# A change to a kernel

A Trainium2 kernel in Tile. Each change is traced through the code before it is run; then its result is given, and at the end why.

## The inputs

From the reference program:

~~~python
D_MODEL = 1024
BATCH = 1
SEQ = 256
DEPTH = 1
D_MIX = D_MODEL
D_CONV = D_MIX // 2
D_RET = D_MIX - D_CONV
N_RET_HEADS = 4
RET_HEAD_DIM = D_RET // N_RET_HEADS
CONV_WIDTH = 31
CHUNK = 128
D_FF = ((8 * D_MODEL // 3 + 255) // 256) * 256
D_PLE = 256
ROPE_BASE = 10000.0
EPS = 1e-6
D_IN = 2 * D_CONV + 4 * D_RET
DEPTH_2 = 2
GRID_W = 64
CTX_LEN = 256
N_MIXERS = 2
HEAD_DIM = 64
DA_HEADS = D_MODEL // (2 * HEAD_DIM)
NA_HEADS = D_MODEL // HEAD_DIM
NA_WIN_ROWS = 8
NA_WIN_COLS = 16
D_FF_2 = ((8 * D_MODEL + 3 * 256 - 1) // (3 * 256)) * 256
ROPE_THETA = 10000.0
Q_BLOCK = 128
_drawn_inputs = setup_inputs
def setup_inputs(seed=0):
    out = dict(first_inputs(seed))
    for name, value in second_inputs(seed + 1).items():
        if name != "x":
            out[name + "_2"] = value
    return out
def setup_inputs(seed=0):
    import zlib
    import numpy as np
    out = dict(_drawn_inputs(seed))
    spreads = {}
    factors = {'mix_pre_norm': 4.377,
     'conv_dw_b': 4.599,
     'conv_ln_w': 8.0,
     'conv_ln_b': 8.0,
     'mix_post_norm': 7.416,
     'ffn_pre_norm': 7.502,
     'ffn_post_norm': 8.0,
     'ple_post_norm': 8.0,
     'ada_b_2': 4.408,
     'norm_mix_2': 8.0,
     'norm_ffn_2': 5.067,
     'da_lambda_q1_2': 7.526,
     'da_lambda_k1_2': 8.0,
     'da_subln_2': 8.0,
     'na_rpb_2': 200.0,
     'norm_final_2': 23.274}
    for name, (base, spread) in spreads.items():
        noise = np.random.default_rng([zlib.crc32(name.encode()), seed]).standard_normal(out[name].shape)
        drawn = base * np.exp(spread * noise) if base else spread * noise
        out[name] = __import__('jax').numpy.asarray(drawn.astype(out[name].dtype))
    for name, factor in factors.items():
        out[name] = (out[name] * factor).astype(out[name].dtype)
    return out
~~~

## The kernel

This version passes the check below. Parts that the changes do not touch are left out, as marked.

~~~python
from contextlib import ExitStack, nullcontext
import concourse.bass as bass
import concourse.tile as tile
from concourse import mybir
from concourse._compat import with_exitstack
F32 = mybir.dt.float32
F32R = mybir.dt.float32r
AF = mybir.ActivationFunctionType
ALU = mybir.AluOpType
AX = mybir.AxisListType
PSUM = bass.MemoryType.PSUM
P = 128
D = 1024
KD = D // P
T = 256
FF = 2816
KF = FF // P
KH = KF // 2
NCONV = 31
EPS = 1e-6
ADA1 = 2
LAST = 5
DVE_TAPS = 31, 0, 0, 0
U4_ACT = 2
SB_AT = 1
XCAT = 2
FILLS = 6, 1, 5, 3, 1, 12, 1, 5, 99
WO_AT = {1: (0,), 2: (1, 2), 3: (3,), 4: (4,), 5: (5,), 6: (6,), 7: (7,)}
WIDE2 = 4
LAM_INIT = 0.2
NEG = -1.0e30
V_MIXPRE, V_MIXPOST, V_FFNPRE, V_FFNPOST, V_PLEPOST = 0, 8, 16, 24, 32
V_NMIX, V_NFFN, V_FINAL = 40, 56, 72
V_ADAB = 80
V_DWB, V_LNW, V_LNB, V_SUBLN, V_DWW = 176, 180, 184, 188, 189
V_MASK = V_DWW + 128
V_DWT = V_MASK + 32
V_ALL = V_DWT + 4 * NCONV
C_ID, C_AC, C_AS = 0, 128, 384
C_ALL = 640
R_C, R_S, R_DEC = 0, 256, 512
R_ALL = 512 + 1024
def f32(ap):
    return ap.bitcast(F32)
@with_exitstack
def body(ctx, tc, a):
    nc = tc.nc
    pe, act, dve, pool = nc.tensor, nc.scalar, nc.vector, nc.gpsimd
    const = ctx.enter_context(tc.tile_pool(name="const", bufs=1))
    resp = ctx.enter_context(tc.tile_pool(name="res", bufs=1))
    actp = ctx.enter_context(tc.tile_pool(name="act", bufs=1))
    wp = ctx.enter_context(tc.tile_pool(name="w", bufs=3))
    tmp = ctx.enter_context(tc.tile_pool(name="tmp", bufs=1))
    small = ctx.enter_context(tc.tile_pool(name="small", bufs=8))
    pmm = ctx.enter_context(tc.tile_pool(name="pmm", bufs=3, space=PSUM))
    pss = ctx.enter_context(tc.tile_pool(name="pss", bufs=2, space=PSUM))
    pst = ctx.enter_context(tc.tile_pool(name="pst", bufs=2, space=PSUM))
    pso = ctx.enter_context(tc.tile_pool(name="pso", bufs=1, space=PSUM))
    def bank(pool_, tag):
        return pool_.tile([P, 512], F32, tag=tag, name=tag)
    RINGS = {"x": 16, "q": 12, "pt": 4, "o": 8}
    def slot(ring, dt=F32):
        return actp.tile([P, 512], dt, tag=ring, name=ring, bufs=RINGS[ring])
    def ring(i):
        return "q" if i < 10 else "pt" if i < 14 else "o"
    def tmp1(tag="t1", bufs=4):
        return tmp.tile([P, 256], F32, tag=tag, name=tag, bufs=bufs)
    def tmp2(tag="t2", bufs=3):
        return tmp.tile([P, 512], F32, tag=tag, name=tag, bufs=bufs)
    h = [resp.tile([P, T], F32, name=f"h{k}") for k in range(KD)]
    hc2 = [resp.tile([P, 2 * T], F32, name=f"hc{k}") for k in range(KD // 2)]
    hc = [hc2[k // 2][:, (k % 2) * T:(k % 2 + 1) * T] for k in range(KD)]
    vec = const.tile([P, V_ALL], F32, name="vec")
    tab = const.tile([P, C_ALL], F32, name="tab")
    act.dma_start(out=vec[:, :8], in_=a["vec"][:, :8])
    act.dma_start(out=h[0], in_=a["x"][:, 0, :])
    ident = tab[:, C_ID:C_ID + P]
    ones = const.tile([P, P], F32, name="ones")
    dve.memset(ones, 1.0)
    first = small.tile([P, 1], F32, tag="first", name="first", bufs=1)
    act.activation(first, ones[:, 0:1], AF.Silu)
    def col(base, k=0):
        return vec[:, base + k:base + k + 1]
    last_load, last_conv = [None], [None, None]
    def load(src, n, tag="raw", bufs=4, after=None):
        raw = wp.tile([P, 1024], F32, tag=tag, name=tag, bufs=bufs)
        with tc.issue_after(after) if after is not None else nullcontext():
            dma = nc.sync.dma_start(out=raw[:, :n], in_=src)
        last_load[0] = dma.ins
        return raw
    def weights(src, sizes, raws=()):
        out, s = [], 0
        for n in sizes:
            hi = wp.tile([P, 1024], F32R, tag="hi", name="hi", bufs=5)
            lo = wp.tile([P, 1024], F32R, tag="lo", name="lo", bufs=5)
            raw = raws[len(out)] if raws else load(src[:, s:s + n], n)
            last_conv[:] = [act.copy(hi[:, :n], raw[:, :n]).ins,
                            dve.tensor_tensor(lo[:, :n], raw[:, :n], f32(hi[:, :n]), op=ALU.subtract).ins]
            out.append((hi, lo))
            s += n
        return out
    def per_k(parts, counts, cols):
        return [tuple(t[:, k * cols:(k + 1) * cols] for t in part) for part, n in zip(parts, counts) for k in range(n)]
    def w_blocks(src, raws=()):
        return [per_k([part], [KD], P) for part in weights(src, (1024, 1024), raws)]
    def w_wide(src):
        return per_k(weights(src, (1024, 1024)), (4, 4), T)
    def split(src, hi, lo):
        act.copy(hi, src)
        return dve.tensor_tensor(lo, src, f32(hi), op=ALU.subtract)
    def split_scaled(src, c, hi, lo):
        act.activation(hi, src, AF.Copy, scale=c)
        return dve.scalar_tensor_tensor(out=lo, in0=src, scalar=c, in1=f32(hi), op0=ALU.mult, op1=ALU.subtract)
    last_mm = [None]
    last_exp = [None]
    def both_free(mm):
        if last_exp[0] is not None:
            tc.add_manual_dep(mm.ins, last_exp[0].name, mybir.DependencyInfo(
                mybir.DependencyClass.NoSync, mybir.DependencyReason.DATA), reason="both banks")
    def mm3(out, w, xs, first=True, last=True):
        n = len(xs)
        for k in range(n):
            (wh, wl), (xh, xl) = w[k], xs[k]
            pe.matmul(out, wh, xh, start=first and k == 0, stop=False)
            pe.matmul(out, wh, xl, start=False, stop=False)
            last_mm[0] = pe.matmul(out, wl, xh, start=False, stop=last and k == n - 1).ins
    def mm3_wide(out, w, xs, first=True, last=True):
        n = len(xs)
        for k in range(n):
            (wh, wl), x = w[k], xs[k]
            end = last and k == n - 1
            if end:
                pe.matmul(out[:, :T], wl, x[:, :T], start=False, stop=False)
            last_mm[0] = pe.matmul(out, wh, x, start=first and k == 0, stop=end).ins
            if not end:
                last_mm[0] = pe.matmul(out[:, :T], wl, x[:, :T], start=False, stop=False).ins
    def halves(ps):
        t = tmp1()
        dve.tensor_reduce(out=t, in_=ps.rearrange("p (j t) -> p t j", j=2), axis=AX.X, op=ALU.add)
        return t
    def mm3_tok(out, w, xs, ts_, first=True, last=True):
        n = len(xs)
        for k in range(n):
            (wh, wl), (xh, xl) = w[k], xs[k]
            pe.matmul(out, xh[:, ts_], wh, start=first and k == 0, stop=False)
            pe.matmul(out, xh[:, ts_], wl, start=False, stop=False)
            last_mm[0] = pe.matmul(out, xl[:, ts_], wh, start=False, stop=last and k == n - 1).ins
    CS = (slice(0, P), slice(P, 2 * P))
    def behind(ins):
        return tc.issue_after(ins) if ins is not None else nullcontext()
    def part(xs, v):
        return [(xh[:, v * T:(v + 1) * T], xl[:, v * T:(v + 1) * T]) for xh, xl in xs]
    mhalf = const.tile([P, 4], F32, name="mhalf")
    dve.memset(mhalf, -0.5)
    def inv_sqrt(out, src, scale):
        n = out.shape[-1]
        dve.tensor_scalar(out=out, in0=src, scalar1=scale, scalar2=EPS, op0=ALU.mult, op1=ALU.add)
        pool.tensor_tensor(out, out, mhalf[:, :n], op=ALU.pow)
    class Stat:
        def __init__(self, n, of=1024):
            self.n, self.of, self.acc, self.left = n, of, None, of // P
        def add(self, src):
            n = self.n
            self.left -= 1
            if self.acc is None:
                self.acc = tmp1("acc", 3)
                act.activation(self.acc[:, :n], src, AF.Square)
                return
            sq = tmp1("sq", 2)
            self.last_sq = act.activation(sq[:, :n], src, AF.Square).ins
            if self.left:
                self.last_add = dve.tensor_tensor(self.acc[:, :n], self.acc[:, :n], sq[:, :n], op=ALU.add).ins
            else:
                self.last = sq
        def rstd(self, r=None, columns=False, keep=True, fill=None):
            nt = self.n // P
            ps = bank(pst, "t")
            for src in (self.acc, self.last):
                for t in range(nt):
                    mm = pe.matmul(ps[:, t:t + 1], src[:, t * P:(t + 1) * P], ones[:, 0:1],
                                   start=src is self.acc and t == 0, stop=src is self.last and t == nt - 1)
            if fill:
                fill[0](mm.ins)
            v = small.tile([P, 4], F32, tag="rv", name="rv", bufs=4)
            inv_sqrt(v[:, :nt], ps[:, :nt], 1.0 / self.of)
            pb = bank(pst, "t")
            for t in range(nt):
                mm = pe.matmul(pb[:, t * P:(t + 1) * P], v[:, t:t + 1].to_broadcast([P, P]), ident, start=True, stop=True)
            if fill:
                fill[1](mm.ins)
            if not keep:
                return pb
            if r is None:
                r = tmp1("rstd", 3)
            act.copy(r[:, :self.n], pb[:, :self.n])
            return (r, v) if columns else r
    sb = const.tile([P, 2, D], F32, name="sb")
    mod = [const.tile([P, 6, KD, 2], F32, name=f"mod{i}") for i in range(2)]
    def ada_finish(i, comp, t0, t1, src):
        m = mod[i][:, comp, t0:t1]
        b0 = V_ADAB + i * 48 + comp * 8
        dve.tensor_tensor(m, src, vec[:, b0 + t0:b0 + t1].unsqueeze(2).to_broadcast([P, t1 - t0, 2]), op=ALU.add)
        if comp in (1, 4):
            w0 = (V_NMIX if comp == 1 else V_NFFN) + i * 8
            dve.scalar_tensor_tensor(
                out=m, in0=m, scalar=1.0, in1=vec[:, w0 + t0:w0 + t1].unsqueeze(2).to_broadcast([P, t1 - t0, 2]),
                op0=ALU.add, op1=ALU.mult)
    def ada_dve(i, comp, after, tiles=range(KD), acc=None):
        if acc is None:
            acc = small.tile([P, KD, 2], F32, tag="adacc", name="adacc", bufs=2)
        for n in tiles:
            raw = load(a["ada"][(i * 6 + comp) * KD + n], 1024, "adaw", 2, after[0])
            for v in range(2):
                junk = tmp.tile([P, D], F32, tag="junk", name="junk", bufs=1)
                with tc.issue_after(after[1]):
                    dve.scalar_tensor_tensor(
                        out=junk, in0=raw, scalar=1.0, in1=sb[:, v], op0=ALU.mult, op1=ALU.mult, accum_out=acc[:, n, v:v + 1])
        if tiles[-1] < KD - 1:
            return acc
        ada_finish(i, comp, 0, KD, acc)
    def mcol(i, comp, k, v):
        return mod[i][:, comp, k, v:v + 1]
    ps = bank(pmm, "mm")
    xs = []
    for ks in ((0,), (1,), (2, 3), (4, 5), (6, 7)):
        raw = load(a["w_in"][0][:, ks[0] * T:(ks[-1] + 1) * T], len(ks) * T)
        for k in ks:
            if k:
                nc.sync.dma_start(out=h[k], in_=a["x"][:, k, :])
        (w,) = weights(None, (len(ks) * T,), [raw])
        for k in ks:
# ... lines 232 to 234 left out
            for j in range(2):
                c0 = (k - ks[0]) * T + j * P
                mm3(ps[:, j * T:(j + 1) * T], [tuple(z[:, c0:c0 + P] for z in w)], xs[-1:], k + j == 0, k == KD - 1 and j == 1)
    nc.sync.dma_start(out=vec[:, 8:], in_=a["vec"][:, 8:])
    def in_products(i):
        w = w_blocks(a["w_in"][i])
        ps = bank(pso, "o") if i == 3 else bank(pmm, "mm")
        for j in range(2):
            mm3(ps[:, j * T:(j + 1) * T], w[j], xs)
        return ps
    def times_r(ps):
        t = tmp2()
        dve.tensor_tensor(t.rearrange("p (j t) -> p j t", j=2), ps.rearrange("p (j t) -> p j t", j=2),
                          rx[:, :T].unsqueeze(1).to_broadcast([P, 2, T]), op=ALU.mult)
        return t
    PAD = NCONV - 1
    nc.sync.dma_start(out=tab, in_=a["tab"])
    st = Stat(T)
    with tc.issue_after(last_conv[0]), tc.issue_after(last_conv[1]):
        for k in range(KD):
            st.add(h[k])
# ... lines 256 to 259 left out
    for c in range(4):
        if c:
            ps = in_products(c)
        conv_pin = last_conv[1]
        gu = times_r(ps)
        sg = tmp1()
# ... lines 266 to 271 left out
        if nd < NCONV:
            cw = [slot("x") for _ in range(2)]
            with tc.issue_after(conv_pin):
                for i in range(nd // 16, 2):
                    d0 = V_DWW + c * 32 + i * 16
# ... lines 277 to 304 left out
    dve.tensor_tensor(sm, sm, conv_y[3], op=ALU.add)
    pm = bank(pst, "t")
    pe.matmul(pm[:, :T], ones, sm, start=True, stop=True)
    st = Stat(T, 512)
    for c in range(4):
        dve.scalar_tensor_tensor(out=conv_y[c], in0=pm[:, :T], scalar=-1.0 / 512, in1=conv_y[c], op0=ALU.mult, op1=ALU.add)
        st.add(conv_y[c])
    r = st.rstd(keep=False)
    for c in range(4):
        t = tmp1()
        dve.tensor_tensor(t, conv_y[c], r[:, :T], op=ALU.mult)
        act.activation(t, t, AF.Silu, scale=col(V_LNW, c), bias=col(V_LNB, c))
        s = slot("x", F32R)
        split(t, s[:, :T], s[:, T:])
        ys[c] = (s[:, :T], s[:, T:])
    rtab = [slot("pt") for _ in range(3)]
    with tc.issue_after(last_load[0]):
        for i in range(3):
            nc.sync.dma_start(out=rtab[i], in_=a["rtab"][:, i * 512:(i + 1) * 512])
    for o in (R_C, R_S):
        dve.tensor_tensor(rtab[0][:, o:o + T], rtab[0][:, o:o + T], rx[:, :T], op=ALU.mult)
    qk = []
    for hh in range(4):
        ps = in_products(4 + hh)
        if hh == SB_AT:
            with tc.issue_after(last_load[0]):
                nc.sync.dma_start(out=sb, in_=a["sb"])
            for v in range(2):
                act.activation(sb[:, v], sb[:, v], AF.Silu)
        sw = tmp2()
        act.copy(sw[0:64], ps[64:128])
        act.copy(sw[64:128], ps[0:64])
        s = slot("q")
        s3, p3, w3 = (z.rearrange("p (j t) -> p j t", j=2) for z in (s, ps, sw))
        rc = rtab[0][:, R_C:R_C + T].unsqueeze(1).to_broadcast([P, 2, T])
        rs = rtab[0][:, R_S:R_S + T].unsqueeze(1).to_broadcast([P, 2, T])
        dve.tensor_tensor(s3, p3, rc, op=ALU.mult)
        dve.tensor_tensor(w3, w3, rs, op=ALU.mult)
        dve.tensor_tensor(s, s, sw, op=ALU.add)
        qk.append(s)
    vt = [slot("q") for _ in range(2)]
    for c in range(2):
        w = w_wide(a["w_in"][8 + c])
        ps = bank(pmm, "mm")
        for j in range(2):
            mm3_tok(ps[:, j * T:(j + 1) * T], w, xs, CS[j])
        for j in range(2):
            act.activation(vt[j][:, c * T:(c + 1) * T], ps[:, j * T:(j + 1) * T], AF.Copy, scale=rcol[:, j:j + 1])
    with tc.issue_after(last_load[0]):
        for k in range(KD):
            nc.sync.dma_start(out=hc[k], in_=a["ctx"][:, k, :])
    pt = slot("x")
    nc.sync.dma_start(out=pt, in_=a["p"])
    ph, pl = slot("x", F32R), slot("x", F32R)
    split(pt, ph, pl)
    outs = []
    for hh in range(4):
        q, k = qk[hh][:, :T], qk[hh][:, T:]
        dec = rtab[1 + hh // 2][:, (hh % 2) * T:(hh % 2 + 1) * T]
        ps = bank(pss, "s")
        pe.matmul(ps[:, :T], k[:, :P], q, start=True, stop=True)
        pe.matmul(ps[:, T:T + P], k[:, P:], q[:, P:], start=True, stop=True)
        pT = tmp2()
        dve.tensor_tensor(pT[:, :T], ps[:, :T], dec, op=ALU.mult)
        dve.tensor_tensor(pT[:, T:T + P], ps[:, T:T + P], dec[:, :P], op=ALU.mult)
        i = hh % 2
        if i == 0:
            po2 = bank(pst, "t")
            o2 = slot("pt") if hh else slot("x")
        po, o = (z[:, i * T:(i + 1) * T] for z in (po2, o2))
        hs = slice(hh * P, (hh + 1) * P)
        pe.matmul(po[:, :P], pT[:, :P], vt[0][:, hs], start=True, stop=True)
        pe.matmul(po[:, P:T], pT[:, P:T], vt[0][:, hs], start=True, stop=False)
        pe.matmul(po[:, P:T], pT[:, T:T + P], vt[1][:, hs], start=False, stop=True)
        outs.append(o)
        if i == 0:
            continue
        v = small.tile([P, 4], F32, tag="rv", name="rv", bufs=4)
        for t in range(4):
            act.activation(o2[:, t * P:(t + 1) * P], po2[:, t * P:(t + 1) * P], AF.Square, accum_out=v[:, t:t + 1])
        inv_sqrt(v, v, 1.0 / 128)
        for t in range(4):
            act.activation(o2[:, t * P:(t + 1) * P], po2[:, t * P:(t + 1) * P], AF.Copy, scale=v[:, t:t + 1])
    gs = [slot("o") for _ in range(2)]
    for c in range(2):
        act.activation(gs[c], times_r(in_products(10 + c)), AF.Silu)
    in_ret = last_load[0], last_conv[1]
    w_pp = per_k(weights(a["w_pp"], (1024, 1024)), (8, 8), P)
    for hh in range(4):
        pt = bank(pst, "t")
        for t in range(2):
            pe.transpose(pt[:, t * P:(t + 1) * P], outs[hh][:, t * P:(t + 1) * P], ident)
        y = tmp1()
        dve.tensor_tensor(y, pt[:, :T], gs[hh // 2][:, (hh % 2) * T:(hh % 2 + 1) * T], op=ALU.mult)
        s = slot("x", F32R)
        split(y, s[:, :T], s[:, T:])
        ys[4 + hh] = (s[:, :T], s[:, T:])
    def post_norm(blocks, stat, ring, pre=None, fill=None):
        r = stat.rstd(keep=False, fill=fill)
        xs, st, done = [], Stat(T), []
        for k in range(KD):
            t = tmp1()
            with tc.issue_after(done[-2]) if k > 1 else nullcontext():
                dve.tensor_tensor(t, blocks[k], r[:, :T], op=ALU.mult)
            op = dve.tensor_tensor(h[k], h[k], t, op=ALU.add)
            s = slot(ring, F32R)
            if pre is None:
                op = split(h[k], s[:, :T], s[:, T:])
            else:
                op = split_scaled(h[k], col(pre, k), s[:, :T], s[:, T:])
                st.add(h[k])
            done.append(op.ins)
            xs.append((s[:, :T], s[:, T:]))
        return xs, st
    def out_proj(name, xs, base):
        st = Stat(T)
        blocks = []
        for c in range(4):
            w = w_blocks(a[name][c])
            ps = bank(pmm, "mm")
            s = slot("q")
            for j in range(2):
                o = ps[:, j * T:(j + 1) * T]
                mm3(o, w[j], xs)
            for j in range(2):
                st.add(ps[:, j * T:(j + 1) * T])
            for j in range(2):
                act.activation(s[:, j * T:(j + 1) * T], ps[:, j * T:(j + 1) * T], AF.Copy, scale=col(base, 2 * c + j))
                blocks.append(s[:, j * T:(j + 1) * T])
        return blocks, st
    px = [(ph[:, k * T:(k + 1) * T], pl[:, k * T:(k + 1) * T]) for k in range(2)]
    pp = []
    def pp_piece(ins):
        c = len(pp)
        ps = bank(pss, "s")
        with behind(ins):
            for j in range(2):
                n = 2 * c + j
                mm3(ps[:, j * T:(j + 1) * T], w_pp[2 * n:2 * n + 2], px)
        s = slot("pt")
        act.activation(s, ps, AF.Copy, scale=0.5)
        pp.append(s)
    blocks, st = out_proj("w_out", ys, V_MIXPOST)
    pp_piece(last_mm[0])
    xs, st_x = post_norm(blocks, st, "x", V_FFNPRE, (pp_piece, lambda ins: [pp_piece(ins) for _ in range(2)]))
    with tc.issue_after(st.last_sq), tc.issue_after(st.last_add):
        w_next = [w_blocks(a["ffn1"][j]) for j in range(2)]
    st = st_x
    rx = st.rstd()
    stc = Stat(T)
    for k in range(KD):
        stc.add(hc[k])
    rc_ = stc.rstd()
    fs = []
    for j in range(KF):
        w = w_next[j] if j < 2 else w_blocks(a["ffn1"][j])
        ps = bank(pmm, "mm")
        for i in range(2):
            mm3(ps[:, i * T:(i + 1) * T], w[i], xs)
        gu = tmp2()
        op = dve.tensor_tensor(
            gu.rearrange("p (j t) -> p j t", j=2), ps.rearrange("p (j t) -> p j t", j=2),
            rx[:, :T].unsqueeze(1).to_broadcast([P, 2, T]), op=ALU.mult)
        if j == 1:
            in_ffn = last_load[0], op.ins
        sg = tmp1()
        act.activation(sg, gu[:, :T], AF.Silu)
        dve.tensor_tensor(sg, sg, gu[:, T:], op=ALU.mult)
        s = slot("x" if ring(j) == "pt" else ring(j), F32R)
        split(sg, s[:, :T], s[:, T:])
        fs.append(s)
    def down(name, fs, epilogue, wide=False):
        for n in range(KD):
            ps = bank(pmm, "mm")
            for hf in range(2):
                w = per_k(weights(a[name][2 * n + hf], (6 * P, 5 * P)), (6, 5), P)
                xs = fs[hf * KH:(hf + 1) * KH]
                if not wide or n == KD - 1:
                    mm3(ps[:, :T], w, [(s[:, :T], s[:, T:]) for s in xs], first=hf == 0, last=hf == 1)
                else:
                    mm3_wide(ps, w, xs, first=hf == 0, last=hf == 1)
            epilogue(n, halves(ps) if wide and n < KD - 1 else ps[:, :T])
    last_lo = [None]
    def norm_mod(i, comp, xs, src, r, v, o):
        new = not xs
        for k in range(KD):
            if new:
                s = slot("x", F32R)
                xs.append((s[:, :T], s[:, T:]))
            t = tmp1()
            dve.scalar_tensor_tensor(out=t, in0=src[k], scalar=mcol(i, comp + 1, k, v), in1=r, op0=ALU.mult, op1=ALU.mult)
            sh = mcol(i, comp, k, v)
            hi, lo = xs[k][0][:, o:o + T], xs[k][1][:, o:o + T]
            act.activation(hi, t, AF.Identity, bias=sh)
            last_lo[0] = dve.scalar_tensor_tensor(out=lo, in0=t, scalar=sh, in1=f32(hi), op0=ALU.add, op1=ALU.subtract).ins
    def parts(ring="x"):
        tiles = [slot(ring, F32R) for _ in range(KD)]
        return [(s[:, :T], s[:, T:]) for s in tiles]
    st = Stat(T)
    blocks = []
    def ep(n, ps):
        if n == XCAT:
            ada_dve(0, 0, in_ret)
            ada_dve(0, 1, in_ret)
            norm_mod(0, 0, xc, hc, rc_[:, :T], 1, 0)
            for comp in (2, 4, 3):
                ada_dve(0, comp, in_ffn)
        st.add(ps)
        if n % 2 == 0:
            blocks.append(slot("x"))
        s = blocks[-1]
        act.activation(s[:, (n % 2) * T:(n % 2 + 1) * T], ps, AF.Copy, scale=col(V_FFNPOST, n))
    xc = []
    down("down1", fs, ep)
    early = [], [], [], []
    def quarters(c, i):
        open_ = []
        def run(n, ins):
            j, half = n // 2, n % 2
            if n == 0:
                src = a["wqkv0"][i * 4 + c]
                open_.append((bank(pss, "s"), w_wide(src) if i == 2 else w_blocks(src)))
            ps, w = open_[0]
            o = ps[:, j * T:(j + 1) * T]
            ks = slice(half * 4, half * 4 + 4)
            with behind(ins):
                if i == 2:
                    mm3_tok(o, w[ks], xc[ks], CS[j], half == 0, half == 1)
                else:
                    mm3(o, w[j][ks], xc[ks], half == 0, half == 1)
            if n == 3:
                s = slot("q")
                act.copy(s, ps)
                early[c].append(s)
        return [lambda ins, n=n: run(n, ins) for n in range(4)]
    steps = [f for c in range(3) for i in range(3) for f in quarters(c, i)]
    def fill(n):
        def run(ins):
            for _ in range(min(n, len(steps))):
                steps.pop(0)(ins)
        return run
    fill(FILLS[0])(None)
    xs, _ = post_norm([blocks[n // 2][:, (n % 2) * T:(n % 2 + 1) * T] for n in range(KD)], st, "o",
                      fill=(fill(FILLS[1]), fill(FILLS[2])))
    st = Stat(T)
    for c in range(4):
        w = w_blocks(a["w_pg"][c])
        ps = bank(pmm, "mm")
        for j in range(2):
            mm3(ps[:, j * T:(j + 1) * T], w[j], xs)
        e = pp[c]
        sg = tmp2()
        act.activation(sg, ps, AF.Tanh, scale=0.5)
        dve.scalar_tensor_tensor(out=e, in0=sg, scalar=1.0, in1=e, op0=ALU.add, op1=ALU.mult)
        for j in range(2):
            st.add(e[:, j * T:(j + 1) * T])
    fill(FILLS[3])(last_mm[0])
    r = st.rstd(keep=False, fill=(fill(FILLS[4]), fill(FILLS[5])))
    st = Stat(T)
    for k in range(KD):
        t = tmp1()
        e = pp[k // 2][:, (k % 2) * T:(k % 2 + 1) * T]
        dve.scalar_tensor_tensor(out=t, in0=e, scalar=col(V_PLEPOST, k), in1=r[:, :T], op0=ALU.mult, op1=ALU.mult)
        dve.tensor_tensor(h[k], h[k], t, op=ALU.add)
        st.add(h[k])
    r = st.rstd(keep=False, fill=(fill(FILLS[6]), fill(FILLS[7])))
    xl = parts()
    norm_mod(0, 0, xl, h, r[:, :T], 0, 0)
    lt = slot("pt")
    lam = lt[:, :T].rearrange("p (a b) -> p a b", a=4)
    nc.sync.dma_start(out=lam, in_=a["lam"])
    l2 = lt[:, T:T + P].rearrange("p (a b) -> p a b", a=2)
    dve.tensor_tensor(l2, lam[:, 0:2], lam[:, 2:4], op=ALU.mult)
    le = small.tile([P, 2], F32, tag="le", name="le", bufs=1)
    dve.tensor_reduce(out=le, in_=l2, axis=AX.X, op=ALU.add)
    act.activation(le, le, AF.Exp)
    nlam = const.tile([P, 1], F32, name="nlam")
    dve.tensor_tensor(nlam, le[:, 1:2], le[:, 0:1], op=ALU.subtract)
    dve.tensor_scalar(out=nlam, in0=nlam, scalar1=-LAM_INIT, scalar2=None, op0=ALU.add)
    sub8 = const.tile([P, 1], F32, name="sub8")
    dve.tensor_scalar(out=sub8, in0=col(V_SUBLN), scalar1=(1.0 - LAM_INIT) * 128 ** 0.5, scalar2=None, op0=ALU.mult)
    ac, as_ = tab[:, C_AC:C_AC + T], tab[:, C_AS:C_AS + T]
    SHUF = [(i + 16) % 32 for i in range(32)]
    last_mul = [None]
    def rope(s, ps):
        sh, t = tmp1("rp", 3), tmp1("rp", 3)
        dve.stream_shuffle(sh, ps, SHUF)
        dve.tensor_tensor(t, ps, ac, op=ALU.mult)
        dve.tensor_tensor(sh, sh, as_, op=ALU.mult)
        last_mul[0] = dve.tensor_tensor(s[:, :T], t, sh, op=ALU.add).ins
    late, last_pv = [], [None]
    def flush():
        for dst, on in late:
            with tc.issue_after(last_pv[0]):
                pe.transpose(dst, on, ident)
        late.clear()
    def da_unit(q, k, v, hh, ctx_q, qts, po_all, ats):
# ... lines 602 to 604 left out
        sc = small.tile([P, 16], F32, tag="sc", name="sc", bufs=8)
# ... lines 606 to 610 left out
        ps = [bank(pss, "s")[:, :nq * n] for _ in range(2)]
# ... lines 612 to 629 left out
        pool.tensor_scalar(out=sq, in0=sq, scalar1=128 * EPS, scalar2=None, op0=ALU.mult)
        last_exp[0] = dve.reciprocal(co, s1).ins
        dve.scalar_tensor_tensor(out=co, in0=s0, scalar=nlam, in1=co, op0=ALU.mult, op1=ALU.mult)
        for u in range(nq):
            us = slice(u * n, (u + 1) * n)
            dve.scalar_tensor_tensor(out=p[0][:, us], in0=p[1][:, us], scalar=co[:, u:u + 1], in1=p[0][:, us], op0=ALU.mult, op1=ALU.add)
        pt = bank(pst, "t")
        for j in range(nq * nk):
            pe.transpose(pt[:, j * P:(j + 1) * P], p[0][:, j * P:(j + 1) * P], ident)
        pT = slot("pt")
        act.copy(pT[:, :nq * n], pt[:, :nq * n])
        po = bank(pst, "t")
        for u in range(nq):
            for j in range(nk):
                kt = j + (2 if ctx_q else 0)
                vv = v[kt // 2][:, (kt % 2) * T + (hh % 2) * P:(kt % 2) * T + (hh % 2) * P + P]
                jj = u * nk + j
                mm = pe.matmul(po[:, u * P:(u + 1) * P], pT[:, jj * P:(jj + 1) * P], vv, start=j == 0, stop=j == nk - 1)
        last_pv[0] = mm.ins
        on = tmp.tile([P, 2 * P], F32, tag="on", name="on", bufs=2)
# ... lines 650 to 659 left out
    QK = [[[None] * 2 for _ in range(2)] for _ in range(4)]
    V = [[] for _ in range(4)]
    def qk_piece(c, grp, j):
        def run(ins):
            part_ = weights(a["wqkv0"][grp * 4 + c][:, j * 1024:(j + 1) * 1024], (1024,))
            ps = bank(pmm, "mm")
            with behind(ins):
                mm3(ps[:, :T], per_k(part_, [KD], P), xl)
            ring_ = "q" if (c, j) == (3, 1) else "o"
            raw, hi, lo = tmp2(), slot(ring_, F32R), slot(ring_, F32R)
            act.copy(raw[:, T:], early[c][grp][:, j * T:(j + 1) * T])
            rope(raw, ps[:, :T])
            if grp == 0:
                split_scaled(raw, 0.125, hi, lo)
            else:
                split(raw, hi, lo)
            QK[c][grp][j] = (hi, lo)
        return run
    open_v = [None]
    def v_piece(c, jj):
        def run(ins):
            if jj == 0:
                open_v[0] = bank(pmm, "mm"), w_wide(a["wqkv0"][8 + c])
            ps, w = open_v[0]
            with behind(ins):
                mm3_tok(ps[:, jj * T:(jj + 1) * T], w, xl, CS[jj])
            if jj == 1:
                s = slot("q")
                act.copy(s, ps)
                V[c] += [s, early[c][2]]
        return run
    open_e = [None]
    def early_piece(i, j):
        def run(ins):
            if j == 0:
                src = a["wqkv0"][i * 4 + 3]
                open_e[0] = bank(pmm, "mm"), w_wide(src) if i == 2 else w_blocks(src)
            ps, w = open_e[0]
            o = ps[:, j * T:(j + 1) * T]
            with behind(ins):
                if i == 2:
                    mm3_tok(o, w, xc, CS[j])
                else:
                    mm3(o, w[j], xc)
            if j == 1:
                s = slot("q")
                act.copy(s, ps)
                early[3].append(s)
        return run
    os_, raws = [], []
    def split_raws():
        for raw in raws:
            hi, lo = slot("x", F32R), slot("x", F32R)
            split(raw, hi, lo)
            os_.append((hi, lo))
        raws.clear()
    def da_heads(c, fill):
        def fill_in(u, ins):
            for f in fill.get(u, ()):
                f(ins)
        if c == 3:
            parts = [(slot("x", F32R), slot("x", F32R)) for _ in range(2)]
            u = 0
            for ctx_q in (False, True):
                po_all = bank(pso, "o")
                for i in range(2):
                    for qts in ((0, 1),) if ctx_q else ((0,), (1,)):
                        ins = da_unit(QK[c][0][i], QK[c][1][i], V[c], 2 * c + i, ctx_q, qts, po_all, [i * T + qt * P for qt in qts])
                        for qt in qts:
                            fill_in(u, ins)
                            u += 1
                flush()
                o = T if ctx_q else 0
                for i in range(2):
                    hi, lo = parts[i]
                    split_scaled(po_all[:, i * T:(i + 1) * T], sub8, hi[:, o:o + T], lo[:, o:o + T])
            os_.extend(parts)
            return
        for i in range(2):
            hh = 2 * c + i
            po_all = bank(pso, "o")
            for ctx_q in (False, True):
                for qts in ((0, 1),) if ctx_q else ((0,), (1,)):
                    ins = da_unit(QK[c][0][i], QK[c][1][i], V[c], hh, ctx_q, qts, po_all, [(T if ctx_q else 0) + qt * P for qt in qts])
                    for qt in qts:
                        fill_in(4 * i + 2 * ctx_q + qt, ins)
            flush()
            if c == 1 and i == 0:
                raw = slot("q")
                act.activation(raw, po_all, AF.Copy, scale=sub8)
                raws.append(raw)
                split_raws()
            elif c == 1:
                hi, lo = slot("x", F32R), slot("x", F32R)
                split_scaled(po_all, sub8, hi, lo)
                os_.append((hi, lo))
            else:
                raw = slot("q")
                act.activation(raw, po_all, AF.Copy, scale=sub8)
                raws.append(raw)
    for f in (qk_piece(0, 0, 0), qk_piece(0, 1, 0), fill(FILLS[8]), v_piece(0, 0), v_piece(0, 1)):
        f(None)
    for c in range(3):
        fill = {0: [qk_piece(c, 0, 1)], 1: [qk_piece(c, 1, 1)], 4: [qk_piece(c + 1, 0, 0)], 5: [qk_piece(c + 1, 1, 0)]}
        if c == 0:
            fill.update({2: [early_piece(0, 0)], 3: [early_piece(0, 1)], 6: [v_piece(1, 0)], 7: [v_piece(1, 1)]})
        elif c == 1:
            fill[0].append(early_piece(1, 0))
            fill[1].append(early_piece(1, 1))
            fill.update({2: [early_piece(2, 0)], 3: [early_piece(2, 1)], 6: [v_piece(2, 0)], 7: [v_piece(2, 1)]})
        else:
            fill.update({2: [qk_piece(3, 0, 1)], 3: [qk_piece(3, 1, 1)], 6: [v_piece(3, 0)], 7: [v_piece(3, 1)]})
        da_heads(c, fill)
    split_raws()
    def resid(i, comp, n, ps, v, st=None):
        x = (h, hc)[v][n]
        dve.scalar_tensor_tensor(out=x, in0=ps, scalar=mcol(i, comp, n, v), in1=x, op0=ALU.mult, op1=ALU.add)
        if st is not None:
            st[v].add(x)
    def down_half(comp, hf, fs, st, last=0, between=None):
        def ws(n):
            return per_k(weights(a["down0"][2 * n + hf], (6 * P, 5 * P)), (6, 5), P)
        for n in range(KD - last):
            ps = bank(pmm, "mm")
            mm3(ps, ws(n), fs)
            for v in range(2):
                resid(0, comp, n, ps[:, v * T:(v + 1) * T], v, st)
        for v in range(2):
            for n in range(KD - last, KD):
                ps = bank(pmm, "mm")
                mm3(ps[:, :T], ws(n), part(fs, v))
                resid(0, comp, n, ps[:, :T], v, st)
            if v == 0 and between:
                between()
    open_w = [None]
    def wo_piece(v, n):
        def run(ins):
            if n % 2 == 0:
                open_w[0] = weights(a["wo0a"][n // 2], (768, 768)), bank(pmm, "mm")
            ws, ps = open_w[0]
            o = ps[:, (n % 2) * T:(n % 2 + 1) * T]
            with behind(ins):
                mm3(o, per_k([ws[n % 2]], (6,), P), part(os_[:6], v))
            resid(0, 2, n, o, v)
        return run
    def wo_some(v, ns):
        def run(ins):
            for n in ns:
                wo_piece(v, n)(ins)
        return run
    da_heads(3, {u: [wo_piece(0, n) for n in ns] for u, ns in WO_AT.items()})
    sts = (Stat(T), Stat(T))
    w2 = per_k(weights(a["wo0b"], (1024, 1024)), (8, 8), P)
    xs = [(slot("x", F32R), slot("x", F32R)) for _ in range(KD)]
    def wo_rest(v):
        for n in range(KD):
            if n % 2 == 0:
                ps = bank(pss, "s") if v else bank(pmm, "mm")
            o = ps[:, (n % 2) * T:(n % 2 + 1) * T]
            mm3(o, w2[2 * n:2 * n + 2], part(os_[6:], v))
            resid(0, 2, n, o, v, sts)
    def ffn_norm(v, fill=None):
        norm_mod(0, 3, xs, (h, hc)[v], sts[v].rstd(keep=False, fill=fill)[:, :T], v, v * T)
    def ffn_first(v, ns):
        def run(ins):
            for n in ns:
                with behind(ins):
                    mm3(firsts[n][:, v * T:(v + 1) * T], w0[n], part(xs, v))
        return run
    wo_rest(0)
# ... lines 830 to 838 left out
    def swiglu_tile(jj, pg, pu):
        sg = tmp2()
        act.activation(sg, pg, AF.Silu)
        last_mul[0] = dve.tensor_tensor(sg, sg, pu, op=ALU.mult).ins
        hi, lo = slot(ring(jj), F32R), slot(ring(jj + 1), F32R)
        split(sg, hi, lo)
        return hi, lo
    for hf in range(2):
# ... lines 847 to 852 left out
        for j in range(j0, (hf + 1) * KH):
            w = w_blocks(a["gu0"][j])
            pg, pu = bank(pmm, "mm"), bank(pmm, "mm")
            mm3(pg, w[0], xs)
            mm3(pu, w[1], xs)
            fs.append(swiglu_tile(2 * (j - hf * KH), pg, pu))
            if j == 2:
                in_ffn = last_load[0], last_mul[0]
        if hf == 0:
            ada_dve(0, 5, in_ffn)
        else:
            for comp in range(ADA1):
                ada_dve(1, comp, in_ffn)
        if hf == 0:
            down_half(5, hf, fs, None)
    xs = [(slot("x", F32R), slot("x", F32R)) for _ in range(KD)]
    down_half(5, 1, fs, sts, LAST, lambda: norm_mod(1, 0, xs, h, sts[0].rstd(keep=False)[:, :T], 0, 0))
    norm_mod(1, 0, xs, hc, sts[1].rstd(keep=False)[:, :T], 1, T)
    for comp in range(ADA1, 6):
        ada_dve(1, comp, in_ffn)
    xl = [(x_[:, :T], y_[:, :T]) for x_, y_ in xs]
    os_ = []
    def na_scores(q, k, i, qt):
        (qh, ql), (kh, kl) = q, k
        qs = slice(i * T + qt * P, i * T + (qt + 1) * P)
        ps = [bank(pss, "s") for _ in range(2)]
        for n, (a_, b_) in enumerate(((qh, kh), (qh, kl), (ql, kh))):
            for jj in range(2):
                rows = slice(64 * jj, 64 * jj + 64)
                mm = pe.matmul(ps[jj], a_[rows, qs], b_[rows], start=n == 0, stop=n == 2)
                if n + jj == 0:
                    both_free(mm)
        return ps
    def na_softmax(ps, qt, bt):
        sc = small.tile([P, 16], F32, tag="sc", name="sc", bufs=8)
        b0 = 128 if qt == 0 else 0
        dve.tensor_tensor(ps[:, :T], ps[:, :T], bt[:, b0:b0 + T], op=ALU.add)
        dve.tensor_reduce(out=sc[:, 1:2], in_=ps, axis=AX.X, op=ALU.max, negate=True)
        e = tmp2("e", 3)
        act.activation(e, ps, AF.Exp, bias=sc[:, 1:2], accum_out=sc[:, 2:3])
        last_exp[0] = dve.reciprocal(sc[:, 3:4], sc[:, 2:3]).ins
        dve.tensor_scalar(out=e, in0=e, scalar1=sc[:, 3:4], scalar2=None, op0=ALU.mult)
        return e
    def na_heads(c, q, k, v):
        for i in range(2):
            pTs = [slot("pt") for _ in range(4)] if i == 0 else hc2
            bts = []
            for jj in range(2):
                bts.append(tmp2())
                nc.sync.dma_start(out=bts[jj][:, :384], in_=a["rpb"][4 * c + 2 * i + jj])
            for qt in range(2):
                ps = na_scores(q, k[i], i, qt)
                for jj in range(2):
                    e = na_softmax(ps[jj], qt, bts[jj])
                    pt = bank(pst, "t")
                    for j in range(4):
                        pe.transpose(pt[:, j * P:(j + 1) * P], e[:, j * P:(j + 1) * P], ident)
                    for j in range(2):
                        act.copy(pTs[2 * jj + j].rearrange("p (j t) -> p j t", j=2)[:, :, qt * P:(qt + 1) * P],
                                 pt[:, j * T:(j + 1) * T].rearrange("p (j t) -> p j t", j=2))
            po = bank(pso, "o")
            for kt in (3, 2, 1, 0):
                for jj in (1, 0):
# ... lines 916 to 918 left out
            s = slot("o", F32R)
            split(po[:, :T], s[:, :T], s[:, T:])
            os_.append((s[:, :T], s[:, T:]))
    for c in range(4):
        w = w_blocks(a["wqkv1"][c])
        ps = bank(pmm, "mm")
        for j in range(2):
            mm3(ps[:, j * T:(j + 1) * T], w[j], xl)
        q, k = (slot("q", F32R), slot("q", F32R)), []
        split_scaled(ps, 0.125, *q)
# ... lines 929 to 932 left out
        v = wp.tile([P, 1024], F32, tag="adaw", name="adaw", bufs=2)
        def v_products(j):
            for jj in range(2):
                tt = 2 * j + jj
                mm3_tok(pv[j][:, jj * T:(jj + 1) * T], wv, xs, slice(tt * P, (tt + 1) * P))
            act.copy(v[:, j * 512:(j + 1) * 512], pv[j])
        if c == 0:
            for i in range(2):
                for j in range(2):
                    mm3(pk[j][:, i * T:(i + 1) * T], wk[j], part(xs, i))
                v_products(i)
        for j in range(2):
            ps = pk[j]
            if c:
                mm3(ps, wk[j], xs)
            s = slot("q", F32R), slot("q", F32R)
            split(ps, *s)
            k.append(s)
        if c:
# ... lines 952 to 954 left out
    for c in range(4):
        ws = weights(a["wo1a"][c], (768, 768))
        ps = bank(pmm, "mm")
        for j in range(2):
            n = 2 * c + j
            o = ps[:, j * T:(j + 1) * T]
            mm3(o, per_k([ws[j]], (6,), P), os_[:6])
            resid(1, 2, n, o, 0)
    NE = T + 2
    sts = [Stat(T)]
    w2 = per_k(weights(a["wo1b"], (1024, 1024)), (8, 8), P)
    xs = []
    for n in range(KD):
        if n % 2 == 0:
            ps = bank(pmm, "mm")
        o = ps[:, (n % 2) * T:(n % 2 + 1) * T]
        mm3(o, w2[2 * n:2 * n + 2], os_[6:])
        resid(1, 2, n, o, 0, sts)
        hi, lo = slot("x", F32R), slot("x", F32R)
        sh = mcol(1, 3, n, 0).to_broadcast([P, 2])
        split(sh, hi[:, T:NE], lo[:, T:NE])
        split_scaled(h[n], mcol(1, 4, n, 0), hi[:, :T], lo[:, :T])
        xs.append((hi[:, :NE], lo[:, :NE]))
# ... lines 978 to 980 left out
    fs, xn = [], []
    homes = [slot("pt", F32R) for _ in range(4)]
    for i in range(2):
        t = wp.tile([P, 1024], F32R, tag="adaw", name="adaw", bufs=2)
        homes += [t[:, :512], t[:, 512:]]
    for j in range(KF):
        w = w_blocks(a["gu1"][j])
        if j < WIDE2:
            g, u = tmp2(), tmp2()
            for i, t in enumerate((g, u)):
                ps = bank(pss, "s") if i else bank(pmm, "mm")
                mm3(ps[:, :NE], w[i], xs)
                dve.tensor_tensor(t[:, :NE], ps[:, :NE], rext, op=ALU.mult)
            act.activation(g[:, :T], g[:, :T], AF.Silu, bias=g[:, T:T + 1])
            g = g[:, :T]
            dve.scalar_tensor_tensor(out=g, in0=u[:, :T], scalar=u[:, T:T + 1], in1=g, op0=ALU.add, op1=ALU.mult)
        else:
# ... lines 998 to 1002 left out
            dve.tensor_tensor(g, g, u, op=ALU.mult)
        s = slot("x" if ring(j) == "pt" else ring(j), F32R)
        split(g, s[:, :T], s[:, T:])
        fs.append(s)
        if j == 0:
# ... lines 1008 to 1011 left out
    def ep(n, ps):
        resid(1, 5, n, ps, 0, [st])
        if n % 2 == 0:
            outs.append(slot("x"))
        act.activation(outs[-1][:, (n % 2) * T:(n % 2 + 1) * T], h[n], AF.Copy, scale=col(V_FINAL, n))
# ... lines 1017 to 1021 left out
    for k in (5, 0, 6, 1, 7, 2, 3, 4):
# ... lines 1023 to 1026 left out
        else:
            dve.tensor_tensor(o, o, r[:, :T], op=ALU.mult)
            nc.sync.dma_start(out=a["out"][:, k, :], in_=o)
def arrays(inputs):
    import numpy as np
    g = {k: np.asarray(v) for k, v in inputs.items()}
    o = {}
    def feat(z):
        return np.ascontiguousarray(z.T.reshape(-1, P, z.shape[0]).transpose(1, 0, 2))
# ... lines 1036 to 1038 left out
    def chunks(w, blocks, wide=()):
        kt = w.shape[0] // P
        w4 = w.reshape(kt, P, -1, P)
        out = np.empty((len(blocks), P, kt * len(blocks[0]) * P), np.float32)
        for i, b in enumerate(blocks):
            out[i] = w4[:, :, b, :].transpose((1, 0, 2, 3) if i in wide else (1, 2, 0, 3)).reshape(P, -1)
        return out
    def pairs(n):
        return [[2 * i, 2 * i + 1] for i in range(n // 2)]
# ... lines 1048 to 1053 left out
    def down(w):
        return np.ascontiguousarray(
            w.reshape(2, KH, P, KD, P).transpose(3, 0, 2, 1, 4).reshape(2 * KD, P, KH * P))
# ... lines 1057 to 1071 left out
    def cols(z):
        return np.asarray(z, np.float32).reshape(-1, P).T
# ... lines 1074 to 1078 left out
    vec += [np.tile(0.5 * np.eye(32, dtype=np.float32), (4, 1))]
# ... lines 1080 to 1090 left out
    rel = np.arange(T)[None, :] - np.arange(P)[:, None]
    for hh in range(4):
        lg = np.log(1.0 - 2.0 ** (-5.0 - hh))
        rtab[:, R_DEC + hh * T:R_DEC + (hh + 1) * T] = np.where(rel >= 0, np.exp(lg * np.maximum(rel, 0)), 0.0) * 128 ** -0.5
    fa = (1.0 / (np.float32(10000.0) ** (np.arange(0, 32, 2, dtype=np.float32) / np.float32(32)))).astype(np.float32)
    t = np.arange(T)
# ... lines 1097 to 1114 left out
def kernel(**inputs):
# ... lines 1116 to 1118 left out
    ins = {k: np.ascontiguousarray(v) for k, v in arrays(inputs).items()}
    nc = bacc.Bacc("TRN2", target_bir_lowering=False, num_devices=1)
    aps = {n: nc.dram_tensor(n, v.shape, mybir.dt.from_np(v.dtype), kind="ExternalInput").ap() for n, v in ins.items()}
    aps["out"] = nc.dram_tensor("out", (P, KD, T), F32, kind="ExternalOutput").ap()
    with tile.TileContext(nc, schedule_with_timeline_sim=True) as tc:
        body(tc, aps)
    r = run_bass_kernel_spmd(nc, [ins], core_ids=[0])
# ... lines 1126 to 1128 left out
~~~

## The check

Each version is built for the chip and then run in the instruction-level simulator with its race detector on. The run must end, and the outputs must be finite and agree with the reference within bounds. A version can fail by a data race, a semaphore race, a deadlock, NaN or inf, wrong values, a read of memory that it has not written, or a refusal by the build. The simulator fills memory that was never written with NaN and refuses most reads of bytes that still belong to an earlier tile. Tile gives a tile its slot at its first write; tiles of one tag take their slots in the order in which the code first writes them, while other ready work may be reordered; a deadlock over slots is found when the kernel is built. The race detector takes semaphore waits and drains, with what follows from them, as order. Queue order serves between TensorE's matmuls and transposes, except in the row-tile case below; on another engine it does not order a compute instruction's write after an earlier compute instruction's read, whatever the distance. It also counts as data races, when nothing orders them, two engines on one PSUM bank and 32-partition quadrant, reads included; two matmuls from different row tiles of one tiling mode into one bank and quadrant; and two Pool instructions in which different Q7 cores both read or both write the same 16 partitions, the cores being counted from each operand's start partition. A wait on an engine's compute instruction covers its earlier compute instructions. Most reads of SBUF or PSUM bytes last written under another tensor's name are refused, padding included.

## Change 1, to the kernel above

~~~diff
--- before.py
+++ after.py
@@ -23,7 +23,9 @@
 DVE_TAPS = 31, 0, 0, 0
 U4_ACT = 2
 SB_AT = 1
+ADA3N = 4
 XCAT = 2
+ADA_OUT = 6
 FILLS = 6, 1, 5, 3, 1, 12, 1, 5, 99
 WO_AT = {1: (0,), 2: (1, 2), 3: (3,), 4: (4,), 5: (5,), 6: (6,), 7: (7,)}
 WIDE2 = 4
@@ -353,10 +355,6 @@
     with tc.issue_after(last_load[0]):
         for k in range(KD):
             nc.sync.dma_start(out=hc[k], in_=a["ctx"][:, k, :])
-    pt = slot("x")
-    nc.sync.dma_start(out=pt, in_=a["p"])
-    ph, pl = slot("x", F32R), slot("x", F32R)
-    split(pt, ph, pl)
     outs = []
     for hh in range(4):
         q, k = qk[hh][:, :T], qk[hh][:, T:]
@@ -369,7 +367,7 @@
         dve.tensor_tensor(pT[:, T:T + P], ps[:, T:T + P], dec[:, :P], op=ALU.mult)
         i = hh % 2
         if i == 0:
-            po2 = bank(pst, "t")
+            po2 = bank(pst, "t") if hh else bank(pso, "o")
             o2 = slot("pt") if hh else slot("x")
         po, o = (z[:, i * T:(i + 1) * T] for z in (po2, o2))
         hs = slice(hh * P, (hh + 1) * P)
@@ -388,7 +386,9 @@
     gs = [slot("o") for _ in range(2)]
     for c in range(2):
         act.activation(gs[c], times_r(in_products(10 + c)), AF.Silu)
-    in_ret = last_load[0], last_conv[1]
+    raw_p = slot("x")
+    with tc.issue_after(last_load[0]):
+        nc.sync.dma_start(out=raw_p, in_=a["p"])
     w_pp = per_k(weights(a["w_pp"], (1024, 1024)), (8, 8), P)
     for hh in range(4):
         pt = bank(pst, "t")
@@ -399,6 +399,8 @@
         s = slot("x", F32R)
         split(y, s[:, :T], s[:, T:])
         ys[4 + hh] = (s[:, :T], s[:, T:])
+    ph, pl = slot("x", F32R), slot("x", F32R)
+    in_out = last_load[0], split(raw_p, ph, pl).ins
     def post_norm(blocks, stat, ring, pre=None, fill=None):
         r = stat.rstd(keep=False, fill=fill)
         xs, st, done = [], Stat(T), []
@@ -423,9 +425,9 @@
             w = w_blocks(a[name][c])
             ps = bank(pmm, "mm")
             s = slot("q")
-            for j in range(2):
-                o = ps[:, j * T:(j + 1) * T]
-                mm3(o, w[j], xs)
+            for g in range(2):
+                for j in range(2):
+                    mm3(ps[:, j * T:(j + 1) * T], w[j][4 * g:4 * g + 4], xs[4 * g:4 * g + 4], g + j == 0, g + j == 2)
             for j in range(2):
                 st.add(ps[:, j * T:(j + 1) * T])
             for j in range(2):
@@ -445,6 +447,7 @@
         act.activation(s, ps, AF.Copy, scale=0.5)
         pp.append(s)
     blocks, st = out_proj("w_out", ys, V_MIXPOST)
+    acc0 = ada_dve(0, 0, in_out, range(ADA_OUT))
     pp_piece(last_mm[0])
     xs, st_x = post_norm(blocks, st, "x", V_FFNPRE, (pp_piece, lambda ins: [pp_piece(ins) for _ in range(2)]))
     with tc.issue_after(st.last_sq), tc.issue_after(st.last_add):
@@ -504,17 +507,18 @@
     blocks = []
     def ep(n, ps):
         if n == XCAT:
-            ada_dve(0, 0, in_ret)
-            ada_dve(0, 1, in_ret)
+            ada_dve(0, 0, in_ffn, range(ADA_OUT, KD), acc0)
+            ada_dve(0, 1, in_ffn)
             norm_mod(0, 0, xc, hc, rc_[:, :T], 1, 0)
-            for comp in (2, 4, 3):
+            for comp in (2, 4):
                 ada_dve(0, comp, in_ffn)
+            acc3.append(ada_dve(0, 3, (in_ffn[0], last_lo[0]), range(ADA3N)))
         st.add(ps)
         if n % 2 == 0:
             blocks.append(slot("x"))
         s = blocks[-1]
         act.activation(s[:, (n % 2) * T:(n % 2 + 1) * T], ps, AF.Copy, scale=col(V_FFNPOST, n))
-    xc = []
+    xc, acc3 = [], []
     down("down1", fs, ep)
     early = [], [], [], []
     def quarters(c, i):
~~~

### Trace

1. The hunks in order.
 - Constants `ADA3N = 4` and `ADA_OUT = 6` are added.
 - The early load and split of `a["p"]` (three "x" slots) is removed.
 - `po2` for `hh == 0` moves from pool `pst` to the one bank of `pso`.
 - `in_ret` is removed. `raw_p = slot("x")` is loaded before `w_pp`.
 - `ph, pl` are split after the four retention `ys`, and `in_out` is set.
 - `out_proj` runs its matmuls in two K halves, with one start and one stop per bank.
 - After `out_proj`, `ada_dve(0, 0, in_out, range(6))` gives `acc0`.
 - In `ep`, comp 0 gets tiles 6..7 with `acc0`; comps 1, 2 and 4 run whole; comp 3 runs `range(4)` and its accumulator goes into the list `acc3`.

2. Removed block and its later readers. The readers of `ph` and `pl` are `px = [(ph[:, k * T:...` and then `pp_piece`. Both stand below the new `ph, pl = slot("x", F32R), slot("x", F32R)`. `raw_p` is written over all 512 columns by the DMA, then read by `split(raw_p, ph, pl)`. `split` returns the DVE instruction, so `.ins` exists. `in_ret` had two visible users, both in `ep`, and both now name `in_ffn`. No dangling name remains in the printed code.

3. Does the "x" ring of 16 stall? At `raw_p` the live slots are four conv `ys` and whatever the left-out lines 232 to 234 hold for `xs`. The `o2` of `hh == 0` lives until its transposes. The old code held `ph, pl` over the same stretch, two slots against one now. Then four `ys` and `ph`, `pl` follow, by which time `in_products(11)` has been issued and was the last printed reader of the first `xs` before the name is rebound. Entering `out_proj`, 8 `ys` plus `ph`, `pl` are held, 10 of 16, as in the old order. The first writes also follow code order: the `raw_p` DMA, the four `ys`, `ph`, `pl`. `raw_p` is freed only once `split(raw_p, ph, pl)` has written `ph` and `pl`, but these seven, the four conv `ys` and that `o2` make 12 of 16.

4. `po2 = bank(pst, "t") if hh else bank(pso, "o")`. The variable is set only at `i == 0`, thus for `hh` 0 and 2. The bank at `hh == 0` was last used by `in_products(3)`, whose reader is `times_r(ps)` in the conv loop, well before. It is released by the Square and Copy activations at `hh == 1`, and the next printed request for pso is `da_heads`. Inside the bank, each `start=True` matmul clears the bits of the bank. The PSUM page of the Trainium skill says that only bits are cleared, not data. The groups are closed in turn: `po[:, :P]` is one matmul; `po[:, P:T]` starts, then adds with no start between. Values hold.

5. `out_proj`, run by hand for one `c`. (g,j) = (0,0): `first` is true, so the first matmul clears the bank and columns 0..255 accumulate k 0..3. (0,1): `first` is false; columns 256..511 have clear bits, so the first `wh·xh` overwrites and the rest add. (1,0): k 4..7 add to columns 0..255, no stop, since 1 != 2. (1,1): adds and stops. The PSUM page permits this: one `first_mm` on the first matmul in the bank, later groups on disjoint columns. All 128 output partitions are written each time, so every quadrant is covered. `last_mm[0]` is the final matmul, so `pp_piece(last_mm[0])` has its value. The sums are those of the old order.

6. `acc0`. `tiles[-1]` is 5, below 7, so `ada_dve` returns `acc` unfinished, with columns 0..5 written. It needs `sb`, which is loaded and passed through Silu at `SB_AT = 1`. In `ep` at n == 2, `range(6, 8)` with `acc=acc0` writes columns 6 and 7, and `tiles[-1]` = 7 leads to `ada_finish(0, 0, 0, 8, acc)`. All 16 entries are written before they are read.

7. Can "adacc" (bufs 2) deadlock? First writes go acc0, comp 1, comp 2, comp 4, comp 3. Comp 1 takes the second slot, comp 2 waits for `ada_finish` of comp 0, comp 4 for comp 1, comp 3 for comp 2. All of those finishes stand earlier in the code and none waits on a later tile. The issue edges also point backwards: `in_ffn` is set at FFN `j == 1`, and `last_lo[0]` is set by `norm_mod(0, 0, xc, ...)` on the line before its use. The loads and products follow those edges without a cycle.

8. Comp 3. `acc3.append(ada_dve(0, 3, (in_ffn[0], last_lo[0]), range(ADA3N)))` runs tiles 0, 1, 2, 3. `tiles[-1]` = 3 is below 7, so the function returns at `return acc` and `ada_finish(0, 3, ...)` is not reached. Who runs tiles 4..7 and the finish? The diff has no further hunk; `acc3` occurs only in `xc, acc3 = [], []` and in this append. An unchanged left-out line cannot name `acc3`, a name the older version lacks. In printed code the other `ada_dve` calls are (0, 5) and those of block 1.

9. Is `mod[0][:, 3]` read? `ffn_norm` calls `norm_mod(0, 3, xs, ...)`, where `sh = mcol(i, comp, k, v)` is `mod[0][:, 3, k, v]`. It is the bias of `act.activation(hi, t, AF.Identity, bias=sh)` and the scalar of the `lo` operation. `ffn_norm`'s call lies in left-out lines (830 to 838); it is the only printed producer of the gated FFN's `xs`, read by `mm3(pg, w[0], xs)`. The tile `mod0` has its slot from the comp 0 finish, so Tile has an address for the read, yet 16 columns of it (8 k by 2 v) have no writer. The pool is `const` with one buffer, so those bytes hold the fill of never-written memory. Could the biases be finished elsewhere? `ada_finish` is called only inside `ada_dve`, so the printed code says no.

10. Weighing. Slots, bank order, accumulation flags and the moved load of `p` all hold on paper. The comp 3 shift of block 0 is started for half of its tiles and never finished, on every schedule. The forecast is a read of never-written bytes of `mod0` in the FFN normalisation of the attention block. If the run got past that read, NaN would follow into the output, so E is the second choice.

Verdict before the run: it reads memory that it has not written, or goes out of bounds (chance of passing: 3 in 100).

### Result

The version read memory that it had not written, or went out of bounds.

~~~text
RuntimeError: Attempt to read data for sbuf tensor mod0_108 (id: 24) accessed memory that's uninitialized
~~~

## Trying a fix

Steps 8 and 9 found it: `mod0_108` is block 0's `mod` tile, whose component 3 never gets `ada_finish`. A repair can run tiles 4 to 7 with `acc3[0]` before `ffn_norm`; after `down("down1", fs, ep)` the split is kept.

~~~diff
--- before.py
+++ after.py
@@ -521,4 +521,5 @@
     xc, acc3 = [], []
     down("down1", fs, ep)
+    ada_dve(0, 3, (in_ffn[0], last_lo[0]), range(ADA3N, KD), acc3[0])
     early = [], [], [], []
     def quarters(c, i):
~~~

`range(ADA3N, KD)` fills the other eight accumulator entries and ends at 7, so `ada_finish` writes all 16 columns of component 3. Both issue edges and the waits for "adaw", "junk" and "adacc" slots point to earlier code, and the next "adacc" tile comes only with component 5. The remaining risk is a changed schedule or a second fault that the uninitialized read hid; the trace's hand checks of slots and sums make that small. Chance of passing: 88 in 100.

The patched version passed the check.

The run confirms that finishing component 3 after `down("down1", fs, ep)` removes the uninitialized read and brings no second failure in this check; the patched version was not run on a chip. The patch cures the fault. It keeps the split, though tiles 4 to 7 stand before the attention rather than among its pieces. The fills of `da_heads` for `c == 0` would be another place for them.

## Why change 1 failed

A value computed in parts is written only when the call with the last part runs the finish: `ada_dve` leaves at `return acc` while `tiles[-1] < KD - 1`. That rule comes from the kernel's code, and the refusal from the check. Before the change, `for comp in (2, 4, 3):` ran all eight tiles in one call. By the code a chip would also be harmed: it would use leftover SBUF bytes as the FFN shift (not run).

The trace in hindsight. The forecast was right. Steps 8 and 9 decided it, and they hold. One detail of step 7 is false: `norm_mod(0, 0, xc, ...)` is not on the line before the use of `last_lo[0]`, because the loop `for comp in (2, 4):` stands between them; the edge still points backwards, so its conclusion holds. The result, with the repair, settles that no left-out line finishes component 3 before it is read. Steps 3 and 9 rested partly on left-out lines, for the first `xs` and for the calls of `ffn_norm`. The moves of steps 2 to 7 stay in the patched version, which clears them for this check.

To carry over. When a loop that fills an accumulator is split by tile ranges, check that some later call covers the remaining tiles and reaches the finishing branch before the result's first reader.
